# A change to a kernel

A Trainium2 kernel in raw Bass. Each change is traced through the code before it is run; then its result is given, and at the end why.

## The inputs

From the reference program:

~~~python
D_MODEL = 1024
BATCH = 1
SEQ = 512
DEPTH = 2
DEC_BATCH = 8
DEC_SEQ = 16
PAST_LEN = 1024
CHUNK = 64
N_EVEN = (DEPTH + 1) // 2
N_ODD = DEPTH // 2
H_A = 4
DK_A = 64
DV_A = 128
R_A = 16
GATE_NORM_A = 16.0
A_QK = H_A * DK_A
A_V = H_A * DV_A
H_B = 8
D_B = 64
B_W = H_B * D_B
BAND_CHUNKS = 8
WIN_B = BAND_CHUNKS * CHUNK
MAX_REL = 128
H_C = 16
D_C = 64
C_W = H_C * D_C
Q_BLOCK = 128
FOX_BIAS_INIT = 2.0
D_FF = 2816
EPS = 1e-6
E_IN = 2 * A_QK + 2 * A_V + R_A + 3 * B_W
O_IN = 3 * C_W + H_C
kernel_name = "hybrid_streaming_gla_band_fox_macaron"
_drawn_inputs = setup_inputs
def setup_inputs(seed: int = 0) -> dict:
    key = jax.random.key(seed)
    ks = iter(jax.random.split(key, 32))
    def nrm(shape, scale):
        return jax.random.normal(next(ks), shape, jnp.float32) * scale
    lb = min(WIN_B, PAST_LEN)
    return {
        "x_prompt": nrm((BATCH, SEQ, D_MODEL), 1.0),
        "x_sample": nrm((DEC_BATCH, DEC_SEQ, D_MODEL), 1.0),
        "state_gla": nrm((N_EVEN, DEC_BATCH, H_A, DK_A, DV_A), 0.5),
        "cache_band_k": nrm((N_EVEN, DEC_BATCH, lb, H_B, D_B), 1.0),
        "cache_band_v": nrm((N_EVEN, DEC_BATCH, lb, H_B, D_B), 1.0),
        "cache_fox_k": nrm((N_ODD, DEC_BATCH, PAST_LEN, H_C, D_C), 1.0),
        "cache_fox_v": nrm((N_ODD, DEC_BATCH, PAST_LEN, H_C, D_C), 1.0),
        "cache_fox_logf": jax.nn.log_sigmoid(FOX_BIAS_INIT + nrm((N_ODD, DEC_BATCH, PAST_LEN, H_C), 1.0)),
        "norm_g": 1.0 + nrm((DEPTH, 3, D_MODEL), 0.05),
        "ffn_w_gu": nrm((DEPTH, 2, D_MODEL, 2 * D_FF), D_MODEL ** -0.5),
        "ffn_w_down": nrm((DEPTH, 2, D_FF, D_MODEL), D_FF ** -0.5),
        "even_w_in": nrm((N_EVEN, D_MODEL, E_IN), D_MODEL ** -0.5),
        "gla_w_alpha_up": nrm((N_EVEN, R_A, A_QK), R_A ** -0.5),
        "gla_b_alpha": nrm((N_EVEN, A_QK), 0.1),
        "gla_norm_g": 1.0 + nrm((N_EVEN, DV_A), 0.05),
        "band_rel_bias": nrm((N_EVEN, H_B, 2 * MAX_REL + 1), 0.5),
        "even_w_out": nrm((N_EVEN, A_V + B_W, D_MODEL), (A_V + B_W) ** -0.5),
        "odd_w_in": nrm((N_ODD, D_MODEL, O_IN), D_MODEL ** -0.5),
        "fox_b_f": FOX_BIAS_INIT + nrm((N_ODD, H_C), 0.1),
        "odd_w_out": nrm((N_ODD, C_W, D_MODEL), C_W ** -0.5),
        "final_norm_g": 1.0 + nrm((D_MODEL,), 0.05),
    }
def setup_inputs(seed=0):
    import zlib
    import numpy as np
    out = dict(_drawn_inputs(seed))
    spreads = {}
    factors = {}
    for name, (base, spread) in spreads.items():
        noise = np.random.default_rng([zlib.crc32(name.encode()), seed]).standard_normal(out[name].shape)
        drawn = base * np.exp(spread * noise) if base else spread * noise
        out[name] = __import__('jax').numpy.asarray(drawn.astype(out[name].dtype))
    for name, factor in factors.items():
        out[name] = (out[name] * factor).astype(out[name].dtype)
    return out
~~~

## The kernel

This version passes the check below. Parts that the changes do not touch are left out, as marked.

~~~python
import numpy as np
import concourse.bass as bass
from concourse import mybir
from contextlib import ExitStack
F32 = mybir.dt.float32
F32R = mybir.dt.float32r
BF16 = mybir.dt.bfloat16
I32 = mybir.dt.int32
ALU = mybir.AluOpType
ACT = mybir.ActivationFunctionType
P = 128
D_MODEL, SEQ, DEC_BATCH, DEC_SEQ, PAST = 1024, 512, 8, 16, 1024
# ... lines 13 to 22 left out
H_B, H_C, DH = 8, 16, 64
SCALE = DH ** -0.5
EPS = 1e-6
SLAB = 16 * P
# ... lines 27 to 39 left out
def plan():
    out, slab, unit, norm, side = [], 0, 0, 0, 0
    for kind, index in (("ffn", 0), ("even", 0), ("ffn", 1), ("ffn", 2), ("odd", 0), ("ffn", 3)):
# ... lines 43 to 46 left out
        unit += 1 + (FFN_UNITS if kind == "ffn" else IN_UNITS + OUT_UNITS + sum(OWN_UNITS[kind].values()))
        norm += 1
    return out, slab, unit, norm
def trunk_program(nc, ins, outs):
    PLAN, _, UNITS, NORMS = plan()
    ctx = ExitStack()
    base = (nc.sbuf_base + 63) // 64 * 64
    at_x = base
    at_w = at_x + KT * T * 4
    at_a = at_w + 6 * SLAB * 4
    at_in = (at_a, at_a + 24 * T * 4)
    at_hid = (at_a + 16 * T * 4, at_a)
    at_xn, at_h = at_in[0], at_hid[0]
    at_g = at_a + 40 * T * 4
    at_acc = at_g + 4 * T * 4
    at_c = at_acc + T * 4
    def place(name, shape, dt, at):
        return nc.alloc_sbuf_tensor_at(name, shape, dt, offset=at)
    x_res = place("x_res", [P, KT, T], F32, at_x)
    xn = [(place(f"xn_hi{e}", [P, KT, T], F32R, at_in[e]), place(f"xn_lo{e}", [P, KT, T], F32R, at_in[e] + KT * T * 4))
          for e in range(2)]
    hid = [(place(f"h_hi{e}", [P, FF_A, T], F32R, at_hid[e]),
            place(f"h_lo{e}", [P, FF_A, T], F32R, at_hid[e] + FF_A * T * 4))
           for e in range(2)]
    first_squares = place("first_squares", [P, KT, T], F32, at_hid[0])
    y_out = place("y_out", [P, KT, T], F32, at_in[0])
    w_raw = place("w_raw", [P, 2, SLAB], F32, at_w)
    w_hi = place("w_hi", [P, 2, SLAB], F32R, at_w + 2 * SLAB * 4)
    w_lo = place("w_lo", [P, 2, SLAB], F32R, at_w + 4 * SLAB * 4)
    gate = place("gate", [P, 2, T], F32, at_g)
    prod = place("prod", [P, 2, T], F32, at_g + 2 * T * 4)
    sq_sum = place("sq_sum", [P, T], F32, at_acc)
    c_at = [at_c]
    def const(name, shape, dt=F32):
        size = int(np.prod(shape[1:])) * (2 if dt == BF16 else 4)
        t = place(name, shape, dt, c_at[0])
        c_at[0] += (size + 31) // 32 * 32
        return t
    ident = const("ident", [P, P])
    ones = const("ones", [P, P])
    mean_model = const("mean_model", [P, 1])
# ... lines 88 to 106 stand in the diff
    cum64 = const("cum64", [P, P])
    cum16 = const("cum16", [P, P])
    keep64 = const("keep64", [P, P])
    own_rows = const("own_rows", [P, DEC_BATCH])
    w_alpha = const("w_alpha", [R_A + 1, H_A * DK])
    head_gain = const("head_gain", [P, 1])
    chunk_last = const("chunk_last", [P, 2, 16])
    at_e = (c_at[0] + 63) // 64 * 64
    end = nc.sbuf_usable_end
    tile_b = T * 4
    inv_rms = place("inv_rms", [P, T], F32, at_e + 7 * tile_b)
    qa = place("qa", [P, 2, T], F32, at_h)
    ka = place("ka", [P, 2, T], F32, at_h + 2 * tile_b)
    ag = place("ag", [P, 4, T], F32, at_h + 4 * tile_b)
    va = place("va", [P, TT, 512], F32, at_h + 8 * tile_b)
    qb = place("qb", [P, 4, T], F32, at_h + 12 * tile_b)
    kb = place("kb", [P, 4, T], F32, at_h + 16 * tile_b)
    vb = place("vb", [P, TT, 512], F32, at_h + 20 * tile_b)
    ls_tmp = place("ls_tmp", [P, TT * 256], F32, at_g)
    decay = place("decay", [P, 2, T], F32, at_g)
    o_head = place("o_head", [P, H_A, T], F32, at_g)
    ar = place("ar", [R_A + 1, T], F32, at_e)
    log_a = place("log_a", [P, TT * 256], F32, at_e + tile_b)
    e_cum = place("e_cum", [P, 2, T], F32, at_e + 3 * tile_b)
    qa1 = place("qa1", [P, 2, T], F32, at_e + tile_b)
    k_in = place("k_in", [P, 2, T], F32, at_e + 5 * tile_b)
    assert at_e + 7 * tile_b <= end
    sq_head = place("sq_head", [P, T], F32, at_e)
    diag_a = place("diag_a", [P, 2, TT, P], F32, at_e + 5 * tile_b)
    o_tmp = place("o_tmp", [P, T], F32, at_e + 7 * tile_b)
    assert at_e + 8 * tile_b <= end
    att = place("att", [P, TT, 512], F32, at_xn)
    k_own = place("k_own", [P, DEC_BATCH, 256], F32, at_xn + 10240)
    s_hist = place("s_hist", [P, 9, 2, P], F32, at_xn + 18432)
    k_tok = place("k_tok", [P, TT, 256], F32, at_g + 2 * tile_b)
    s_dec = place("s_dec", [P, DEC_BATCH, 2, P], F32, at_xn + 32768)
    RING = 5
    kv_ring = [place(f"kv_ring{r}", [P, 4, 512], F32, at_w + r * SLAB * 4) for r in range(RING)]
    p_s = place("p_s", [P, 2, 2, SEQ], F32, at_w + RING * SLAB * 4)
    def attention_tiles(tag, at_prompt, at_sample, cols):
        t = {}
        t["p_bias"] = place(tag + "_p_bias", [P, 2, 2, SEQ], F32, at_prompt)
        t["p_pt"] = place(tag + "_p_pt", [P, 2, 2, SEQ], F32, at_prompt + 8192)
        t["s_pt"] = place(tag + "_s_pt", [P, cols], F32, at_prompt + 16384)
        assert at_prompt + 16384 + cols * 4 <= end
        t["s_s"] = [place(f"{tag}_s_s{u}", [P, cols], F32, at_sample + u * cols * 4) for u in range(2)]
# ... lines 153 to 158 stand in the diff
    qc = place("qc", [P, KT, T], F32, at_hid[1])
    kc = place("kc", [P, KT, T], F32, at_hid[1] + KT * tile_b)
    vc = place("vc", [P, TT, D_MODEL], F32, at_hid[1] + 2 * KT * tile_b)
    clf = place("clf", [P, 8, P], F32, at_e)
    after_w = place("after_w", [P, 1024], F32, at_e + 4096)
    c_after = place("c_after", [P, 1024], F32, at_e + 8192)
    upto_w = place("upto_w", [P, SEQ], F32, at_e + 12288)
    lf_tok = place("lf_tok", [P, TT, H_C], F32, at_e + 14336)
    logit = place("logit", [H_C, T], F32, at_g)
    lf = place("lf", [H_C, T], F32, at_g + tile_b)
    lf_tmp = place("lf_tmp", [H_C, T], F32, at_g + 2 * tile_b)
    neg_f = place("neg_f", [H_C, T], F32, at_g + 3 * tile_b)
    ps = ctx.enter_context(nc.psum_tensor("ps", [P, 8, 512], F32))
    def unit_ap(u):
        return ps[:, 2 * u:2 * u + 2, 0:HALF]
    def flat(bank, n, cols):
        return ps[:, bank:bank + n, :].rearrange("p b c -> p (b c)")[:, 0:cols]
    def halves(ap):
        return ap.rearrange("p (a c) -> p a c", a=2)
    def tile_of(t, j):
        if isinstance(j, int):
            return halves(t[:, j, :])
        return t[:, bass.ds(j, 1), :].rearrange("p o (a c) -> p (o a) c", a=2)
    def row_of(t, j, lo=0, hi=None):
        if isinstance(j, int):
            return t[:, j, lo:hi]
        return t[:, bass.ds(j, 1), lo:hi].rearrange("p o c -> p (o c)")
    made = {}
    def sem(name):
        if name not in made:
            made[name] = ctx.enter_context(nc.semaphore(name))
        return made[name]
    x_loaded = [sem(f"x_loaded{i}") for i in range(KT // 2)]
    gains_loaded, consts_loaded = sem("gains_loaded"), sem("consts_loaded")
    raw_loaded = [sem("raw_loaded0"), sem("raw_loaded1")]
    hi_done, lo_done = sem("hi_done"), sem("lo_done")
    half_loaded, half_hi, half_lo = sem("half_loaded"), sem("half_hi"), sem("half_lo")
# ... lines 196 to 208 left out
    def load_slabs(sp, ph, kind, first, count, n0, fresh=0, given=0):
# ... lines 210 to 216 left out
        with sp.Fori(fresh // 2, count // 2) as i:
# ... lines 218 to 224 left out
    def hi_next(i, step, u, n0, units_before, cols=SLAB):
# ... lines 226 to 230 left out
    def lo_next(pool, n, slot, cols=SLAB):
# ... lines 232 to 236 left out
        last = None
# ... lines 238 to 251 left out
    def rs_chain(dve, src, c0, cols, done0):
# ... lines 253 to 258 left out
        for _ in range(3):
# ... lines 260 to 353 left out
    def ffn_segments(ph):
# ... lines 355 to 357 left out
        for kind, count, per in (("up_a", FF_A, 2), ("down_a", KT, 1), ("up_b", FF_B, 2), ("down_b", KT, 1)):
            segs.append((kind, count, per, n, q))
            n += count
            q += count * per
        return segs
    def next_cols(kind, u):
        return SLAB if u % 4 == 3 else P * (FF_A if kind == "down_a" else FF_B)
    def ffn_pe(pe, ph):
# ... lines 366 to 368 left out
        for kind, count, per, n0, q0 in ffn_segments(ph):
            if kind.startswith("up"):
# ... lines 371 to 391 left out
                with pe.Fori(1 if kind == "up_a" else 0, count // 2) as i:
# ... lines 393 to 397 left out
            else:
                kts = FF_A if kind == "down_a" else FF_B
                hb = h0 + (0 if kind == "down_a" else FF_A)
                with pe.Fori(0, count // 4) as i:
# ... lines 402 to 407 left out
    def ffn_act(act, ph):
# ... lines 409 to 412 left out
        for kind, count, per, n0, q0 in ffn_segments(ph):
            if kind.startswith("up"):
# ... lines 415 to 425 left out
                with act.Fori(1 if kind == "up_a" else 0, count // 2) as i:
                    for u in range(2):
                        body(i, u, (i * 2 + u) * 2 + q0)
            else:
# ... lines 430 to 438 left out
                if last_ph and kind == "down_b":
                    for s in range(count):
                        body(0, s, 8, s < count - 1)
                else:
                    with act.Fori(0, count // 4) as i:
                        for u in range(4):
                            body(i, u, 4)
    def ffn_pool(pool, ph):
# ... lines 447 to 449 left out
        for kind, count, per, n0, q0 in ffn_segments(ph):
            last = ph is PLAN[-1] and kind == "down_b"
            if last:
                for s in range(count - 1):
                    lo_next(pool, n0 + s + 1, (n0 + s + 1) % 2, next_cols(kind, s))
                continue
            if kind.startswith("down"):
                with pool.Fori(0, count // 4) as i:
# ... lines 458 to 461 left out
            with pool.Fori(0, count // 2) as i:
# ... lines 463 to 469 left out
    def ffn_dve(dve, ph):
# ... lines 471 to 473 left out
        for kind, count, per, n0, q0 in ffn_segments(ph):
            if kind.startswith("up"):
# ... lines 476 to 494 left out
                with dve.Fori(1 if kind == "up_a" else 0, count // 2) as i:
                    for u in range(2):
                        body(i * 2 + u, u, q0 + 2 * u, q0 + 2 * u + 1)
            else:
# ... lines 499 to 502 left out
                with dve.Fori(0, count // 4) as i:
# ... lines 504 to 511 left out
    def mix_at(ph):
        q = ph["unit"]
        n = ph["slab"]
        own = sum(OWN_UNITS[ph["kind"]].values())
        return dict(small=(n, q), fm=(n + 1, q + 2), tok=(n + 1 + IN_SLABS, q + 2 + 2 * IN_SLABS + own),
                    out=(n + 1 + IN_SLABS + TOK_SLABS, q + 1 + IN_UNITS + own))
    def fm_unit(ph, s):
        return ph["unit"] + 2 + sum(n for at_, n in OWN_UNITS[ph["kind"]].items() if at_ <= s)
    def fm_runs(ph):
        cuts = [2] + [at_ for at_ in OWN_UNITS[ph["kind"]] if 2 < at_ < IN_SLABS] + [IN_SLABS]
        return list(zip(cuts, cuts[1:]))
    def proj_pe(pe, ph, own):
        m, r = mix_at(ph), ph["norm"]
        x_hi, x_lo = xn[ph["side"]]
        n0, q = m["small"]
# ... lines 527 to 581 left out
    def proj_act(act, ph, own):
        m = mix_at(ph)
        n0, q0 = m["small"]
# ... lines 585 to 598 left out
    def out_act(act, ph):
        n0, q0 = mix_at(ph)["out"]
        r = ph["norm"] + 1
        (band if ph["kind"] == "even" else fox).slab_space(act, (n0 + 1) % 2)
# ... lines 603 to 620 left out
    def proj_dve(dve, ph, small, fm_tiles, tok_dst, own):
        norm_dve(dve, ph["norm"], ph["unit"])
        m = mix_at(ph)
        small(m["small"][1] % 4)
# ... lines 625 to 633 left out
        n0, q0 = m["tok"]
        for s in range(TOK_SLABS):
            dst = tok_dst(s)
            for tt in range(TT):
                dve.wait_ge(unit_ready, q0 + 4 * s + (1, 2, 4)[tt // 2])
                ins_ = nc.vector.tensor_scalar(out=dst[:, tt, :], in0=ps[:, (2 * q0 + tt) % 8, 0:256],
                                               scalar1=rs[1][:, tt:tt + 1], scalar2=None, op0=ALU.mult)
                if tt in (1, 3, 4):
                    ins_.then_inc(unit_free, 2 if tt == 4 else 1)
    def out_dve(dve, ph):
        n0, q0 = mix_at(ph)["out"]
        r = ph["norm"] + 1
        clear_sum(dve)
        with dve.Fori(0, KT // 4) as i:
            for u in range(4):
                s = i * 4 + u
                add_dve(dve, s, s + q0, (q0 + u) % 4, 1.0)
                dve.wait_ge(unit_free, s + (q0 + 1))
                split_dve(dve, r, s, KT * r, ph["next_side"])
                acc_dve(dve, s, u, (KT * r, SQ_STEPS * r))
    BAND_ORDER = dict(
        pe=("sS0", "sTa0 S0 sTc0 sVa0 S1 sS1 T0 sVc0 T1 S2 sX0 sTa1 T2 V0 S3 T3 sTc1 sVa1 T4 sS0+ T5 V1 sVc1 T6 V2 sX1 "
                   "T7 V3"),
        act=("sE0", "sCa0 sCc0 E0 E1 E2 C0 E3 C1 sE1 sH0 E4 C2 sCa1 E5 C3 sCc1 E6 C4 E7 C5 C6 W C7 sE0+ sH1 H"),
        dve=("sM0", "M0 M1 R0 M2 R1 M3 sM1 sO0 R2 M4 R3 M5 sL0 R4 M6 R5 M7 R6 R7 sM0+ sO1 sL1 L"),
        pool=("sQ0", "sQ1 sQ0+ N0 N1 N2 N3 N4 N5 N6 N7"))
    FOX_ORDER = dict(
        pe=("sS0", "sTa0 sTb0 S0 sTc0 S1 sS1 T0 S2 T1 sVa0 T2 sVb0 sTa1 sVc0 T3 sTb1 S3 sX0 sTc1 V0 T4 V1 sS0+ T5 sVa1 "
                   "T6 sVb1 T7 V2 sVc1 V3 sX1"),
        act=("sE0", "sCa0 sCb0 E0 sCc0 E1 E2 E3 C0 C1 sE1 E4 C2 E5 C3 sCa1 sCb1 sH0 sCc1 E6 C4 E7 C5 C6 W C7 sE0+ H "
                    "sH1"),
        dve=("sM0", "M0 M1 R0 R1 M2 M3 R2 sM1 M4 R3 M5 sO0 R4 R5 M6 M7 sL0 R6 R7 sM0+ sO1 L sL1"),
        pool=("sQ0", "sQ1 N0 N1 N2 N3 sQ0+ N4 N5 N6 N7"))
    class Attention:
        def __init__(self, tag, pairs, cached, q, k, v, out0, out, masked, order, tiles, loads):
            self.pairs, self.cached, self.q, self.k, self.v, self.out0 = pairs, cached, q, k, v, out0
# ... lines 670 to 675 stand in the diff
            two = lambda n: [s(n + "0"), s(n + "1")]
            self.bias_loaded, self.logits_ready, self.max_step = two("bias_loaded"), s("logits_ready"), s("max_step")
# ... lines 678 to 683 stand in the diff
            self.sprobs_ready, self.spt_ready, self.spt_copied = s("sprobs_ready"), s("spt_ready"), s("spt_copied")
            self.sk_used, self.sv_used, self.so_ready = s("sk_used"), s("sv_used"), s("so_ready")
            self.sinv_done, self.so_scaled = s("sinv_done"), s("so_scaled")
            self.sot_ready, self.sot_hi, self.sot_lo = s("sot_ready"), s("sot_hi"), s("sot_lo")
        def stream(self, n):
# ... lines 689 to 715 stand in the diff
            head, order = self.order[eng]
            for i in range(-1, self.pairs):
                for name in [f"{h}+" for h in head.split()] if i < 0 else order.split():
                    it = i + 1 if name.endswith("+") else i
                    name = name.rstrip("+")
                    if it == self.pairs or (name == "W" and i < self.pairs - 1):
                        continue
                    stage, arg = (name[:2], name[2:]) if name[0] == "s" else (name[:1], name[1:])
                    if stage[0] == "s":
                        pieces[stage](2 * it + int(arg[-1]), *arg[:-1])
                    else:
                        pieces[stage](it, *([int(arg)] if arg else []))
        def ring_wait(self, sp, c):
            if c >= RING:
# ... lines 730 to 742 stand in the diff
            for hh in range(2):
                sp.dma_start(self.tiles["p_bias"][:, i % 2, hh, :], self.loads["prompt_bias"](i, hh)
                             ).then_inc(self.bias_loaded[i % 2], 16)
        def load_sample_bias(self, sp, n):
            if n >= 2:
                sp.wait_ge(self.spt_ready, len(self.parts) * (n - 1))
            for cols, src in self.loads["sample_bias"](n):
                sp.dma_start(self.tiles["s_s"][n % 2][:, cols], src).then_inc(self.sbias_loaded[n % 2], 16)
        def sp(self, sp, keys_given, values_given):
            if self.chunks == 1:
                self.load_sample_bias(sp, 0)
                self.load_prompt_bias(sp, 0)
            self.load_sample_bias(sp, 1)
            self.load_prompt_bias(sp, 1)
            keys, values = (1, 0) if self.chunks == 2 else (3, 1)
            for n in range(self.units):
                if self.chunks == 2 and keys_given <= n + keys < self.units:
                    self.load_keys(sp, n + keys)
                if values_given <= n + values < self.units:
                    for ch in range(self.chunks):
                        self.load_values(sp, n + values, ch)
                if n + 2 < self.units:
                    self.load_sample_bias(sp, n + 2)
                if self.chunks == 1 and n + keys < self.units:
                    self.load_keys(sp, n + keys)
                if n % 2 == 1 and n + 3 < self.units:
                    self.load_prompt_bias(sp, (n + 3) // 2)
        def pe(self, pe):
            parts = self.parts
            steps = len(parts)
            p_bias, p_pt, s_pt, qz_s, s_s, s_o = (self.tiles[t] for t in ("p_bias", "p_pt", "s_pt", "qz_s", "s_s", "s_o"))
            def logits(i, it):
                g, n, cols = 8 * i + 2 * it, P * (it + 1), slice(it * P, (it + 1) * P)
                if g:
                    pe.wait_ge(self.max_step, g)
                for hh in range(2):
                    rows = slice(64 * hh, 64 * hh + 64)
                    last = nc.tensor.matmul(ps[:, hh, 0:n], self.q[rows, i, cols], self.k[rows, i, 0:n], start=True,
                                            stop=not self.masked)
                    if not self.masked:
                        last.then_inc(self.logits_ready, 1)
                if self.masked:
                    for hh in range(2):
                        nc.tensor.matmul(ps[:, hh, n - P:n], ident_b[:, :], causal_b[:, :], start=False,
                                         stop=True).then_inc(self.logits_ready, 1)
            def turn_probs(i, l):
                g, it, hh = 8 * i + l, l // 2, l % 2
                pe.wait_ge(self.scaled, g + 1)
                if g:
                    pe.wait_ge(self.pt_copied, g)
                for jt in range(it + 1):
                    last = nc.tensor.transpose(ps[:, 2, jt * P:(jt + 1) * P], p_s[:, hh, it % 2, jt * P:(jt + 1) * P],
                                               ident[:, :])
                last.then_inc(self.pt_ready, 1)
            def values(i, it):
                pe.wait_ge(self.pt_copied, 8 * i + 2 * it + 2)
                if i:
                    pe.wait_ge(self.ot_lo, i)
                for jt in range(it + 1):
                    for hh in range(2):
                        rows = slice(64 * hh, 64 * hh + 64)
                        last = nc.tensor.matmul(ps[rows, 3, it * P:(it + 1) * P],
                                                self.v[:, jt, i * P + 64 * hh:i * P + 64 * hh + 64],
                                                p_pt[:, hh, it % 2, jt * P:(jt + 1) * P], start=jt == 0, stop=jt == it)
                last.then_inc(self.o_ready, 1)
            def s_logits(n):
                b, g = self.stream(n)
                pe.wait_ge(self.sqz_done, n + 1)
                if n:
# ... lines 812 to 822 stand in the diff
                                     own_causal_b[:, 112 - b * DEC_SEQ:112 - b * DEC_SEQ + P], start=True, stop=False)
                for p in range(4):
                    last = nc.tensor.matmul(ps[32 * p:32 * p + 32, bank, 0:P], qz_s[:, n % 2, p, :],
                                            self.k[:, 4 * g + p, SEQ:T], start=not self.masked, stop=True)
                last.then_inc(self.slogits_ready, 1)
            def s_turn_probs(n, part):
                pe.wait_ge(self.sprobs_ready, n + 1)
                t0, count = parts[part]
                for j in range(count):
                    last = nc.tensor.transpose(ps[:, 4 + t0 // 4, j * P:(j + 1) * P],
                                               s_s[n % 2][:, (t0 + j) * P:(t0 + j + 1) * P], ident[:, :])
                last.then_inc(self.spt_ready, 1)
            def s_values(n, part):
                b, g = self.stream(n)
# ... lines 837 to 844 stand in the diff
                    for p in range(4):
# ... lines 846 to 852 stand in the diff
                last.then_inc(self.so_ready if part == "c" else self.sv_used, 1)
            def s_turn_out(n):
                pe.wait_ge(self.so_scaled, n + 1)
                nc.tensor.transpose(ps[:, 7, P:2 * P], s_o[:, :], ident[:, :]).then_inc(self.sot_ready, 1)
            self.run("pe", dict(S=logits, T=turn_probs, V=values, sS=s_logits, sT=s_turn_probs, sV=s_values,
                                sX=s_turn_out))
        def act(self, act, first_slab):
            parts = self.parts
            steps = len(parts)
            p_pt, s_pt, s_s = (self.tiles[t] for t in ("p_pt", "s_pt", "s_s"))
            def exps(i, l):
                it, hh, n = l // 2, l % 2, P * (l // 2 + 1)
                act.wait_ge(self.max_step, 8 * i + l + 1)
                nc.scalar.activation(p_s[:, hh, it % 2, 0:n], p_s[:, hh, it % 2, 0:n], ACT.Exp, bias=neg_max[:, l:l + 1],
                                     scale=-1.0, accum_out=row_sum[:, l:l + 1]).then_inc(self.probs_ready, 1)
            def copy_probs(i, l):
                it, hh, n = l // 2, l % 2, P * (l // 2 + 1)
                act.wait_ge(self.pt_ready, 8 * i + l + 1)
                if 4 * i + it >= 2:
                    act.wait_ge(self.o_ready, 4 * i + it - 1)
                nc.scalar.activation(p_pt[:, hh, it % 2, 0:n], ps[:, 2, 0:n], ACT.Copy).then_inc(self.pt_copied, 1)
            def out_hi(i):
                act.wait_ge(self.o_ready, 4 * i + 4)
                nc.scalar.activation(self.o_hi[:, i + self.out0, 0:SEQ], ps[:, 3, 0:SEQ],
                                     ACT.Copy).then_inc(self.ot_hi, 1)
            def s_exps(n):
                act.wait_ge(self.smax_step, n + 1)
                tile = s_s[n % 2][:, 0:self.cached + P]
                nc.scalar.activation(tile, tile, ACT.Exp, bias=s_neg_max[:, n % 2:n % 2 + 1], scale=-1.0,
                                     accum_out=s_row_sum[:, n % 2:n % 2 + 1]).then_inc(self.sprobs_ready, 1)
            def s_copy_probs(n, part):
                act.wait_ge(self.spt_ready, steps * n + list(parts).index(part) + 1)
                if part == "a" and n:
                    act.wait_ge(self.so_ready, n)
                t0, count = parts[part]
                nc.scalar.activation(s_pt[:, t0 * P:(t0 + count) * P], ps[:, 4 + t0 // 4, 0:count * P],
                                     ACT.Copy).then_inc(self.spt_copied, 1)
# ... lines 890 to 902 left out
        def pool(self, pool):
            qz_s = self.tiles["qz_s"]
            pool.wait_ge(masks_cast, 5)
            def s_queries(n):
# ... lines 907 to 910 left out
                nc.gpsimd.tensor_tensor(out=qz_s[:, n % 2, :, :].rearrange("p j (h i) -> p j h i", h=2),
                                        in0=frames.unsqueeze(2).broadcast_to([P, 4, 2, DEC_SEQ]),
                                        in1=own_head[:, :].unsqueeze(1).unsqueeze(3).broadcast_to([P, 4, 2, DEC_SEQ]),
# ... lines 914 to 921 left out
        def dve(self, dve):
            p_bias, s_s, s_o = (self.tiles[t] for t in ("p_bias", "s_s", "s_o"))
            def maxes(i, l):
# ... lines 925 to 931 left out
                b0 = self.loads["bias_cols"](it)
# ... lines 933 to 943 left out
            def s_maxes(n):
# ... lines 945 to 947 left out
                nc.vector.memset(s_marks[:, u:u + 1], 0.0)
                nc.vector.tensor_tensor_reduce(out=s_s[u][:, 0:cols], in0=s_s[u][:, 0:cols], in1=flat(4, 3, cols),
                                               scale=-1.0, scalar=-LOWEST, op0=ALU.add, op1=ALU.min,
                                               accum_out=s_neg_max[:, u:u + 1]).then_inc(self.smax_step, 1)
            def s_scale_out(n):
                u = n % 2
                dve.wait_ge(self.sprobs_ready, n + 1)
                nc.vector.reciprocal(s_row_inv[:, u:u + 1], s_row_sum[:, u:u + 1]).then_inc(self.sinv_done, 1)
                dve.wait_ge(self.sinv_done, n + 1)
                dve.wait_ge(self.so_ready, n + 1)
                nc.vector.tensor_scalar(out=s_o[:, :], in0=ps[:, 7, 0:P], scalar1=s_row_inv[:, u:u + 1],
# ... lines 959 to 967 left out
        def finished(self, eng):
            eng.wait_ge(self.ot_lo, self.pairs)
            eng.wait_ge(self.sot_lo, 2 * self.units)
    PB_COPIES = 8
    p_bias_dram = nc.dram_tensor("p_bias_dram", (H_C, PB_COPIES, SEQ), F32, kind="Internal").ap()
    s_bias_dram = nc.dram_tensor("s_bias_dram", (P, DEC_SEQ, PAST + P), F32, kind="Internal").ap()
    band = Attention(
        "band", H_B // 2, WIN, qb, kb, vb, 4, xn[0], False, BAND_ORDER, band_tiles,
        dict(keys=lambda n, ch: ins["band_kc"][n], values=lambda n, ch: ins["band_vc"][n],
             prompt_bias=lambda i, hh: ins["band_bias"][i, :, hh, :], bias_cols=lambda it: 384 - P * it,
             sample_bias=lambda n: [(slice(0, WIN + P), ins["band_bias_s"][n])]))
    fox = Attention(
        "fox", H_C // 2, PAST, qc, kc, vc, 0, xn[1], True, FOX_ORDER, fox_tiles,
        dict(keys=lambda n, ch: ins["fox_kc"][n % 2, n // 2, :, 4 * ch:4 * ch + 4, :],
             values=lambda n, ch: ins["fox_vc"][n % 2, n // 2, :, 4 * ch:4 * ch + 4, :],
# ... lines 983 to 1135 left out
    def gla_among_dve(dve, ph, j):
# ... lines 1137 to 1148 left out
        elif j == 8:
# ... lines 1150 to 1152 left out
            for ft in range(2):
                for lo, hi, n, at_ in spans:
                    src = decay[:, ft, lo:hi].rearrange("p (c i) -> p c i", i=n)[:, :, n - 1]
                    nc.vector.tensor_copy(chunk_last[:, ft, at_:at_ + 8], src).then_inc(g_last, 1)
        elif j == 9:
            dve.wait_ge(g_last, 4)
            dve.wait_ge(g_exp, 2)
            for ft in range(2):
                for lo, hi, n, at_ in spans:
                    nc.vector.tensor_tensor(
                        out=decay[:, ft, lo:hi].rearrange("p (c i) -> p c i", i=n),
                        in0=decay[:, ft, lo:hi].rearrange("p (c i) -> p c i", i=n),
                        in1=chunk_last[:, ft, at_:at_ + 8].unsqueeze(2).broadcast_to([P, 8, n]),
# ... lines 1166 to 1263 left out
    f_ls, f_lf, f_loaded, f_scratch = (sem("fgate_" + n) for n in ("ls", "lf", "loaded", "scratch"))
    def fgate_pe(pe, ph, s):
# ... lines 1266 to 1268 left out
        if s == 4:
            pe.wait_ge(unit_free, q - 3)
            pe.wait_ge(f_lf, 1)
            for tt in range(TT):
                last = nc.tensor.transpose(ps[:, bank(0), tt * H_C:(tt + 1) * H_C], lf[:, tt * P:(tt + 1) * P],
                                           ident[0:H_C, 0:H_C])
            last.then_inc(unit_ready, 1)
        elif s == 6:
# ... lines 1277 to 1279 left out
            for tt in range(TT - 1):
                nc.tensor.matmul(ps[0:H_C, b, tt * P:SEQ], lf_tok[:, tt, :], upto_w[:, 0:SEQ - tt * P],
                                 start=tt == 0, stop=tt == TT - 2)
            nc.tensor.matmul(ps[0:H_C, b + 1, 0:P], lf_tok[:, TT - 1, :], keep16[:, :], start=True,
# ... lines 1284 to 1302 left out
    def fgate_dve(dve, ph, j):
# ... lines 1304 to 1307 left out
        elif j == 8:
            q = fm_unit(ph, 4) + 8 - 1
            dve.wait_ge(unit_ready, q + 1)
            nc.vector.tensor_copy(lf_tok[:, :, :].rearrange("p t h -> p (t h)"),
                                  ps[:, 2 * (q % 4), 0:TT * H_C]).then_inc(unit_free, 1)
        elif j == 12:
            q = fm_unit(ph, 6) + 12 - 2
            dve.wait_ge(unit_ready, q + 1)
            nc.vector.tensor_scalar(out=neg_f[:, :], in0=flat(2 * (q % 4), 2, T)[0:H_C], scalar1=-1.0, scalar2=None,
# ... lines 1317 to 1321 left out
    consts = [(ident, "ident"), (ones, "ones"), (mean_model, "mean_model"), (mean_head, "mean_head"),
              (cum64, "cum64"), (cum16, "cum16"), (keep64, "keep64"), (keep16, "keep16"),
              (own_rows, "own_rows"), (w_alpha, "w_alpha"), (head_gain, "head_gain"), (bias_f, "bias_f"),
# ... lines 1325 to 1327 left out
    def _(sp):
        sp.dma_start(gains[:, :], ins["gains"]).then_inc(gains_loaded, 16)
        src, width = slab_src(PLAN[0], "up_a", 0)
        for k in range(0, KT, 2):
            sp.dma_start(x_res[:, k:k + 2, :], ins["x"][:, k:k + 2, :]).then_inc(x_loaded[k // 2], 16)
            if k == 0:
                sp.dma_start(w_raw[:, 0, 0:SLAB // 2], src[:, 0:SLAB // 2]).then_inc(half_loaded, 16)
                sp.dma_start(w_raw[:, 0, SLAB // 2:], src[:, SLAB // 2:]).then_inc(raw_loaded[0], 16)
        for dst, name in consts:
            sp.dma_start(dst[tuple(slice(None) for _ in dst.shape)], ins[name]).then_inc(consts_loaded, 16)
        for ph in PLAN:
            if ph["kind"] == "ffn":
                for kind, count, per, n0, q0 in ffn_segments(ph):
                    first = FF_A if kind == "up_b" else 0
                    load_slabs(sp, ph, kind, first, count, n0, fresh=2 if n0 == 0 else 0, given=1 if n0 == 0 else 0)
                continue
            m = mix_at(ph)
            small_load(sp, ph)
            load_slabs(sp, ph, "in", 0, 4, m["fm"][0])
            if ph["kind"] == "odd":
                sp.dma_start(clf[:, :, :], ins["fox_clogf"]).then_inc(f_loaded, 16)
                sp.dma_start(after_w[:, :], ins["after_w"]).then_inc(f_loaded, 16)
                sp.dma_start(upto_w[:, :], ins["upto_w"]).then_inc(f_loaded, 16)
                load_slabs(sp, ph, "in", 4, 6, m["fm"][0] + 4)
                early = D_MODEL * 3 // 4
                sp.wait_ge(unit_free, fm_unit(ph, 6) + 12)
                sp.dma_start(p_bias_dram, neg_f[:, 0:SEQ].unsqueeze(1).broadcast_to([H_C, PB_COPIES, SEQ])
                             ).then_inc(f_scratch, 16)
                for b in range(DEC_BATCH):
                    sp.dma_start(s_bias_dram[b * H_C:(b + 1) * H_C, :, PAST:],
                                 neg_f[:, SEQ:].unsqueeze(1).broadcast_to([H_C, DEC_SEQ, P])).then_inc(f_scratch, 16)
                half = DEC_SEQ // 2
                repeated = c_after[:, :].unsqueeze(1).broadcast_to([P, half, PAST])
                sp.dma_start(s_bias_dram[:, 0:half, 0:PAST], repeated).then_inc(f_scratch, 16)
                sp.dma_start(outs["fox_logf"], lf[:, :]).then_inc(logf_stored, 16)
                load_slabs(sp, ph, "in", 10, 2, m["fm"][0] + 10)
                sp.dma_start(s_bias_dram[:, half:, 0:PAST], repeated).then_inc(f_scratch, 16)
                sp.wait_ge(unit_free, m["tok"][1])
                sp.dma_start(outs["fox_k"], kc[:, :, :]).then_inc(kv_odd_stored, 16)
                sp.wait_ge(f_scratch, 16 * (3 + DEC_BATCH))
# ... lines 1368 to 1373 stand in the diff
                load_slabs(sp, ph, "in", 4, IN_SLABS + TOK_SLABS - 4, m["fm"][0] + 4)
            if ph["kind"] == "even":
                sp.wait_ge(unit_free, m["out"][1])
                sp.dma_start(s_dec[:, :, :, :], ins["state"]).then_inc(s_dec_loaded, 16)
                for n in (0, 1):
                    band.load_keys(sp, n)
                band.load_values(sp, 0, 0)
                band.load_keys(sp, 2)
                band.load_values(sp, 1, 0)
                sp.dma_start(outs["band_k"], kb[:, :, :]).then_inc(kv_even_stored, 16)
                sp.dma_start(outs["band_v"], vb[:, :, :]).then_inc(kv_even_stored, 16)
                sp.wait_ge(g_s, 4 * (SEQ // CHUNK))
                sp.dma_start(outs["p_state"], s_hist[:, SEQ // CHUNK, :, :]).then_inc(p_state_stored, 16)
                sp.wait_ge(g_sd, 4 * DEC_BATCH)
                sp.dma_start(outs["s_state"], s_dec[:, :, :, :]).then_inc(s_state_stored, 16)
                sp.wait_ge(g_olo, H_A)
                band.sp(sp, keys_given=3, values_given=2)
# ... lines 1391 to 1399 stand in the diff
        for k in range(0, KT, 2):
            sp.wait_ge(y_done, k + 2)
            sp.dma_start(outs["y"][:, k:k + 2, :], y_out[:, k:k + 2, :]).then_inc(y_stored, 16)
        sp.wait_ge(y_stored, 16 * KT // 2)
        sp.wait_ge(p_state_stored, 16)
        sp.wait_ge(s_state_stored, 16)
        sp.wait_ge(kv_even_stored, 32)
        sp.wait_ge(kv_odd_stored, 48)
        sp.wait_ge(logf_stored, 16)
    @block.gpsimd
    def _(pool):
        pool.wait_ge(half_hi, 1)
        half = slice(0, SLAB // 2)
        nc.gpsimd.tensor_tensor(out=w_lo[:, 0, half], in0=w_raw[:, 0, half], in1=w_hi[:, 0, half].bitcast(F32),
                                op=ALU.subtract).then_inc(half_lo, 1)
        pool.wait_ge(hi_done, 1)
        half = slice(SLAB // 2, SLAB)
        nc.gpsimd.tensor_tensor(out=w_lo[:, 0, half], in0=w_raw[:, 0, half], in1=w_hi[:, 0, half].bitcast(F32),
                                op=ALU.subtract).then_inc(lo_done, 1)
        for ph in PLAN:
            if ph["kind"] == "ffn":
                ffn_pool(pool, ph)
            else:
                proj_pool(pool, ph)
                if ph["kind"] == "even":
                    gla_pool(pool, ph)
                    pool.wait_ge(g_olo, H_A)
                    pool.wait_ge(s_state_stored, 16)
                    band.pool(pool)
                else:
                    pool.wait_ge(unit_free, mix_at(ph)["out"][1])
                    pool.wait_ge(f_scratch, 16 * (3 + DEC_BATCH))
                    pool.wait_ge(logf_stored, 16)
                    fox.pool(pool)
                out_pool(pool, ph, band if ph["kind"] == "even" else fox)
    @block.scalar
    def _(act):
        act.wait_ge(half_loaded, 16)
        nc.scalar.activation(w_hi[:, 0, 0:SLAB // 2], w_raw[:, 0, 0:SLAB // 2], ACT.Copy).then_inc(half_hi, 1)
        act.wait_ge(raw_loaded[0], 16)
        nc.scalar.activation(w_hi[:, 0, SLAB // 2:], w_raw[:, 0, SLAB // 2:], ACT.Copy).then_inc(hi_done, 1)
# ... lines 1441 to 1443 left out
        for ph in PLAN:
# ... lines 1445 to 1452 left out
            else:
# ... lines 1454 to 1457 left out
                fox.act(act, lambda: out_first(act, ph, fox))
# ... lines 1459 to 1461 left out
    def _(dve):
# ... lines 1463 to 1476 left out
        nc.vector.memset(own_head[:, :], 0.0).then_inc(masks_cast, 1)
        dve.wait_ge(masks_cast, 4)
        nc.vector.memset(own_head[0:64, 0:1], 1.0)
        nc.vector.memset(own_head[64:P, 1:2], 1.0).then_inc(masks_cast, 1)
        for ph in PLAN:
# ... lines 1482 to 1501 left out
            else:
                def take_logits(unit):
                    nc.vector.tensor_tensor(out=halves(logit[:, :]), in0=unit_ap(unit)[0:H_C],
                                            in1=halves(inv_rms[0:H_C, :]), op=ALU.mult).then_inc(unit_free, 1)
                    dve.wait_ge(unit_free, ph["unit"] + 2)
                    nc.vector.tensor_scalar(out=logit[:, :], in0=logit[:, :], scalar1=bias_f[:, 0:1], scalar2=None,
# ... lines 1508 to 1513 left out
                fox.dve(dve)
# ... lines 1515 to 1518 left out
    def _(pe):
        for ph in PLAN:
# ... lines 1521 to 1529 left out
            else:
                proj_pe(pe, ph, lambda s: fgate_pe(pe, ph, s))
                pe.wait_ge(unit_free, mix_at(ph)["out"][1])
                fox.pe(pe)
                out_pe(pe, ph, fox.finished)
# ... lines 1535 to 1537 left out
def _layout(i):
# ... lines 1539 to 1544 left out
    out["w_up"] = gu.transpose(0, 4, 2, 3, 1, 5).reshape(4, D_FF // P, P, SLAB)
# ... lines 1546 to 1549 left out
    def fm(w):
        return w.reshape(KT, P, -1, 2, P).transpose(2, 1, 3, 0, 4).reshape(-1, P, SLAB)
    def tok(w):
        return w.reshape(KT, P, -1, 256).transpose(2, 1, 0, 3).reshape(-1, P, SLAB)
# ... lines 1554 to 1565 left out
    out["bias_f"] = a["fox_b_f"].reshape(H_C, 1)
# ... lines 1567 to 1575 left out
    out["fox_clogf"] = a["cache_fox_logf"][0].reshape(DEC_BATCH, 8, P, H_C).transpose(2, 1, 0, 3).reshape(P, 8, P)
# ... lines 1577 to 1604 left out
_OUTS = {"y": (P, KT, T), "p_state": (P, 2, P), "s_state": (P, DEC_BATCH, 2, P), "band_k": (P, 4, T),
         "band_v": (P, TT, 512), "fox_k": (P, KT, T), "fox_v": (P, TT, D_MODEL), "fox_logf": (H_C, T)}
def kernel(**inputs):
# ... lines 1608 to 1611 left out
    ins = {k: nc.dram_tensor("in_" + k, v.shape, mybir.dt.from_np(v.dtype), kind="ExternalInput").ap()
# ... lines 1613 to 1626 left out
    fkp, fks = split(frames(got["fox_k"], D_MODEL), (H_C, DH))
    fvp, fvs = split(tok(got["fox_v"], D_MODEL), (H_C, DH))
    flp, fls = split(got["fox_logf"].T, (H_C,))
# ... lines 1630 to 1634 left out
~~~

## The check

Each version is built for the chip and then run in the instruction-level simulator with its race detector on. The run must end, and the outputs must be finite and agree with the reference within bounds. A version can fail by a data race, a semaphore race, a deadlock, NaN or inf, wrong values, a read of memory that it has not written, or a refusal by the build. The simulator fills memory that was never written with NaN and refuses most reads of bytes that still belong to an earlier tile.

## Change 1, to the kernel above

~~~diff
--- before.py
+++ after.py
@@ -88,19 +88,19 @@
     mean_head = const("mean_head", [P, 1])
     gains = const("gains", [P, (NORMS + 1) * KT])
     keep16 = const("keep16", [P, P])
-    bias_f = const("bias_f", [H_C, 1])
+    small = const("small", [P, 8])
+    own_head, bias_f = small[:, 0:2], small[0:H_C, 2:3]
     ident_b = const("ident_b", [P, P], BF16)
     causal_b = const("causal_b", [P, P], BF16)
     own_causal_b = const("own_causal_b", [P, 240], BF16)
     causal = place("causal", [P, P], F32, at_g + 2 * T * 4)
     own_causal = place("own_causal", [P, 240], F32, at_g + 2 * T * 4 + P * 4)
     rs = [const(f"rs{i}", [P, 20]) for i in range(4)]
-    own_head = const("own_head", [P, 2])
     neg_max = const("neg_max", [P, 8])
     row_sum = const("row_sum", [P, 8])
     row_inv = const("row_inv", [P, 8])
-    s_neg_max, s_row_sum, s_row_inv, s_marks = (
-        const(n, [P, 2]) for n in ("s_neg_max", "s_row_sum", "s_row_inv", "s_marks"))
+    s_stats = const("s_stats", [P, 8])
+    s_neg_max, s_row_sum, s_row_inv, s_marks = (s_stats[:, 2 * i:2 * i + 2] for i in range(4))
     marks = const("marks", [P, 8])
     at_dead = (c_at[0] + 63) // 64 * 64
     c_at[0] = at_dead
@@ -153,6 +153,8 @@
         t["qz_s"] = place(tag + "_qz_s", [P, 2, 4, 32], F32, at_sample + 9216)
         t["s_o"] = place(tag + "_s_o", [P, P], F32, at_sample + 10240)
         return t
+    first_keys = [place(f"first_keys{ch}", [P, 4, 512], F32, at_dead + 8192 + ch * SLAB * 4) for ch in range(2)]
+    assert at_dead + 8192 + 2 * SLAB * 4 <= end
     assert at_g + 10752 <= at_c
     band_tiles = attention_tiles("band", at_e, at_g, WIN + P)
     fox_tiles = attention_tiles("fox", at_dead, at_g, PAST + P)
@@ -670,6 +672,7 @@
             self.o_hi, self.o_lo = out
             self.masked, self.order, self.tiles, self.loads = masked, order, tiles, loads
             self.chunks = cached // 512
+            self.apart = 1 if self.chunks == 2 else 0
             self.units = 2 * pairs
             self.parts = {"a": (0, 4), "c": (4, 1)} if self.chunks == 1 else {"a": (0, 4), "b": (4, 4), "c": (8, 1)}
             s = lambda n: sem(f"{tag}_{n}")
@@ -678,6 +681,7 @@
             self.probs_ready, self.inv_done, self.scaled = s("probs_ready"), s("inv_done"), s("scaled")
             self.pt_ready, self.pt_copied, self.o_ready = s("pt_ready"), s("pt_copied"), s("o_ready")
             self.ot_hi, self.ot_lo = s("ot_hi"), s("ot_lo")
+            self.first_loaded = s("first_loaded")
             self.ring_loaded = [s(f"ring_loaded{r}") for r in range(RING)]
             self.sbias_loaded = two("sbias_loaded")
             self.sqz_done, self.slogits_ready, self.smax_step = s("sqz_done"), s("slogits_ready"), s("smax_step")
@@ -689,27 +693,29 @@
             return (n // 2, n % 2) if self.chunks == 2 else (n, 0)
         def chunk_of(self, n, ch, values):
             if values:
-                return self.chunks * min(2 * n + 2, 2 * self.units - 1) + ch
-            return self.chunks * max(2 * n - 1, 0) + ch
+                return self.chunks * (min(2 * n + 2, 2 * self.units - 1) - self.apart) + ch
+            return self.chunks * (max(2 * n - 1, 0) - self.apart) + ch
         def place_of(self, n, ch, values):
             c = self.chunk_of(n, ch, values)
-            return c % RING, 16 * (c // RING + 1)
+            if c < 0:
+                return first_keys[ch], self.first_loaded, 16 * (ch + 1)
+            return kv_ring[c % RING], self.ring_loaded[c % RING], 16 * (c // RING + 1)
         def chunk_used(self, eng, c):
-            at_, ch = divmod(c, self.chunks)
+            at_, ch = divmod(c + self.chunks * self.apart, self.chunks)
             if at_ == 0 or (at_ % 2 == 1 and at_ < 2 * self.units - 1):
                 eng.wait_ge(self.sk_used, self.chunks * ((at_ + 1) // 2) + ch + 1)
             else:
                 n = self.units - 1 if at_ == 2 * self.units - 1 else at_ // 2 - 1
                 eng.wait_ge(self.sv_used, self.chunks * n + ch + 1)
         def slab_space(self, eng, slot):
-            last = 2 * self.chunks * self.units - 1
+            last = self.chunks * (2 * self.units - self.apart) - 1
             for r in (2 + slot, 4 if slot == 0 else None):
                 if r is not None:
                     self.chunk_used(eng, last - (last - r) % RING)
             if slot == 1:
                 eng.wait_ge(self.pt_ready, 8 * self.pairs)
         def first_slabs_space(self, sp):
-            last = 2 * self.chunks * self.units - 1
+            last = self.chunks * (2 * self.units - self.apart) - 1
             for r in (0, 1):
                 self.chunk_used(sp, last - (last - r) % RING)
         def run(self, eng, pieces):
@@ -730,13 +736,13 @@
                 self.chunk_used(sp, c - RING)
         def load_keys(self, sp, n):
             for ch in range(self.chunks):
-                r, _ = self.place_of(n, ch, False)
+                tile, loaded, _ = self.place_of(n, ch, False)
                 self.ring_wait(sp, self.chunk_of(n, ch, False))
-                sp.dma_start(kv_ring[r][:, :, :], self.loads["keys"](n, ch)).then_inc(self.ring_loaded[r], 16)
+                sp.dma_start(tile[:, :, :], self.loads["keys"](n, ch)).then_inc(loaded, 16)
         def load_values(self, sp, n, ch):
-            r, _ = self.place_of(n, ch, True)
+            tile, loaded, _ = self.place_of(n, ch, True)
             self.ring_wait(sp, self.chunk_of(n, ch, True))
-            sp.dma_start(kv_ring[r][:, :, :], self.loads["values"](n, ch)).then_inc(self.ring_loaded[r], 16)
+            sp.dma_start(tile[:, :, :], self.loads["values"](n, ch)).then_inc(loaded, 16)
         def load_prompt_bias(self, sp, i):
             if i >= 2:
                 sp.wait_ge(self.max_step, 8 * (i - 1))
@@ -812,11 +818,11 @@
                     pe.wait_ge(self.spt_copied, steps * n)
                 bank = 4 + self.chunks
                 for ch in range(self.chunks):
-                    r, loaded = self.place_of(n, ch, False)
-                    pe.wait_ge(self.ring_loaded[r], loaded)
+                    tile, loaded, count = self.place_of(n, ch, False)
+                    pe.wait_ge(loaded, count)
                     for p in range(4):
                         last = nc.tensor.matmul(ps[32 * p:32 * p + 32, 4 + ch, 0:512], qz_s[:, n % 2, p, :],
-                                                kv_ring[r][:, p, :], start=True, stop=True)
+                                                tile[:, p, :], start=True, stop=True)
                     last.then_inc(self.sk_used, 1)
                 if self.masked:
                     nc.tensor.matmul(ps[:, bank, 0:P], ident_b[:, :],
@@ -837,8 +843,8 @@
                 pe.wait_ge(self.spt_copied, steps * n + list(parts).index(part) + 1)
                 t0, count = parts[part]
                 if part != "c":
-                    r, loaded = self.place_of(n, t0 // 4, True)
-                    pe.wait_ge(self.ring_loaded[r], loaded)
+                    tile, loaded, count_loaded = self.place_of(n, t0 // 4, True)
+                    pe.wait_ge(loaded, count_loaded)
                 if part == "a" and n:
                     pe.wait_ge(self.sot_lo, 2 * n)
                 for j in range(count):
@@ -846,7 +852,7 @@
                         if part == "c":
                             v = self.v[:, TT - 1, (4 * g + p) * P:(4 * g + p + 1) * P]
                         else:
-                            v = kv_ring[r][:, j, p * P:(p + 1) * P]
+                            v = tile[:, j, p * P:(p + 1) * P]
                         last = nc.tensor.matmul(ps[32 * p:32 * p + 32, 7, 0:P],
                                                 s_pt[:, (t0 + j) * P + 32 * p:(t0 + j) * P + 32 * p + 32], v,
                                                 start=part == "a" and j == 0, stop=part == "c")
@@ -1368,6 +1374,7 @@
                 sp.wait_ge(logf_stored, 16)
                 fox.load_prompt_bias(sp, 0)
                 fox.load_sample_bias(sp, 0)
+                fox.load_keys(sp, 0)
                 sp.wait_ge(unit_free, m["tok"][1] + 3 * 4)
                 sp.dma_start(outs["fox_v"][:, :, 0:early], vc[:, :, 0:early]).then_inc(kv_odd_stored, 16)
             else:
@@ -1391,9 +1398,8 @@
                 band.first_slabs_space(sp)
             else:
                 sp.wait_ge(unit_free, m["out"][1])
-                fox.load_keys(sp, 0)
+                fox.load_keys(sp, 1)
                 sp.dma_start(outs["fox_v"][:, :, early:], vc[:, :, early:]).then_inc(kv_odd_stored, 16)
-                fox.load_keys(sp, 1)
                 fox.sp(sp, keys_given=2, values_given=0)
                 fox.first_slabs_space(sp)
             load_slabs(sp, ph, "out", 0, 4, m["out"][0])
~~~

### Trace

**Step 1. Inventory.**
- Constants: `own_head` and `bias_f` become slices of `small`. The four `s_*` statistics become slices of `s_stats`. `at_dead` moves.
- `first_keys`: two tiles at `at_dead + 8192`, 8192 bytes each, with an assert against `end`.
- `self.apart` is 1 for fox and 0 for band. A new semaphore `first_loaded` is added per tag.
- `chunk_of`, `place_of`, `chunk_used`, `slab_space` and `first_slabs_space` shift fox numbering by one position.
- `load_keys`, `load_values`, `s_logits` and `s_values` use the returned tile, semaphore and count.
- SP: `fox.load_keys(sp, 0)` moves before the `fox_v` store. `fox.load_keys(sp, 1)` moves ahead of the second `fox_v` store.

**Step 2. Packed constants.** `own_head` is columns 0:2 and `bias_f` is rows 0:16 of column 2. The memsets of `own_head` cover only columns 0 and 1, so they miss the DMA'd bias column. The `consts` loop slices by `dst.shape`, which an access pattern also carries. `s_stats` columns 0:2, 2:4, 4:6 and 6:8 are disjoint. All slices start at partition 0 on 4-byte boundaries, and the later slices of slices keep the same two dimensions. The parameter `small` of `proj_dve` only shadows the tensor locally. This hunk is sound.

**Step 3. Space in bytes.** T = 640 and KT = 8. `at_w` = base + 20480; `at_a` = base + 69632; `at_g` = base + 172032; `at_c` = base + 184832. Constants up to `at_dead`: ident 512, ones 512, two means 64, gains 224, `keep16` 512, small 32, `ident_b` 256, `causal_b` 256, `own_causal_b` 480, rs 384, three statistics 96, `s_stats` 32, marks 32. The sum is 3392. So `at_dead` = base + 188224, already a multiple of 64 past base, and `first_keys` ends at base + 212800. Usable space of about 208 KiB leaves little room past those 212800 bytes. The packing freed exactly 128 bytes. `nc.sbuf_base` is not printed, so this is tight but no printed line refuses it.

**Step 4. What lies under `first_keys` when it is written?** The range is `at_dead` + 8192 to + 24576. The dead constants total 2752, so `at_e` = `at_dead` + 2752.
- `after_w` is 6848..10944, `c_after` 10944..15040, `upto_w` 15040..17088, `lf_tok` 17088..17408, `inv_rms` 20672..23232.
- SP reads of `c_after` end with `sp.wait_ge(f_scratch, 16 * (3 + DEC_BATCH))` = 176, matching 1 + 8 + 1 + 1 transfers.
- `upto_w` and `lf_tok` are read by PE for the forget-gate unit, whose release precedes `unit_free` at `fm_unit(ph, 6) + 12`.
- `inv_rms` scales the logits and presumably the feature tiles. Could a tile still be pending? SP already passed `sp.wait_ge(unit_free, m["tok"][1])`, which covers every unit before the token projection. The printed token loop scales by `rs[1]`, not `inv_rms`.

The printed readers are closed; the feature-tile lines are left out.

**Step 5. Fox tiles overlapping the same bytes.** `p_pt` is +8192..16384 and `s_pt` +16384..20992. Does ACT overwrite keys before PE reads them? `copy_probs` waits on `pt_ready` and `s_copy_probs` on `spt_ready`. Both are raised by PE transposes issued after `sS0`, and the Trainium skill's TensorE page states that matmuls start and complete in program order. `p_bias` ends at +8192, so neither of its slots touches the keys. Later `inv_rms` writes belong to the next norm, after fox.

**Step 6. Ring numbering, fox, 16 units.**
- Keys 0: c = -2, -1, sent to `first_keys`. Keys 1: 0, 1. Values 0: 2, 3. Keys 2: 4, 5. Values 1: 6, 7.
- Load of c = 5 waits for chunk 0: `divmod(2, 2)` = (1, 0), so `sk_used` ≥ 3. That is the first chunk of keys 1, since keys 0 still makes two increments.
- Load of c = 7 waits for chunk 2: (2, 0), so `sv_used` ≥ 1, values 0 chunk a.
- Middle, n = 8: keys at position 14, c = 28, 29; slot 3 and count 16 × 6 = 96 for c = 28.
- End: keys 15 are 56, 57; values 14 are 58, 59; values 15 are 60, 61. `last` = 2 × 31 − 1 = 61. Ring slots 0 and 1 end with 60 and 61, slot 2 with 57 (`sk_used` ≥ 32), slot 3 with 58, slot 4 with 59 (`sv_used` ≥ 30).

Band has `apart` 0 and keeps its old values.

**Step 7. SP order and deadlock.** Keys 1 goes to slots 0 and 1, in `w_raw`, only after `unit_free` ≥ `m["out"][1]`. In `fox.sp`, n = 0 loads values 0 into slots 2 and 3, then n = 1 loads keys 2. Chunk 5 needs only `sS1`; PE reaches it after `sVa0`, whose values have been requested. No cycle forms.

**Step 8. The completion count of `first_loaded`.** `load_keys(sp, 0)` runs:
- ch 0: `sp.dma_start(tile...)` into `first_keys[0]`, `.then_inc(loaded, 16)`.
- ch 1: the same into `first_keys[1]`, on the same semaphore. `ring_wait` does nothing for c = -2 and -1, so both are in flight together.

PE in `s_logits(0)` takes `16 * (ch + 1)`: it waits for 16, reads `first_keys[0]`, then waits for 32 and reads `first_keys[1]`. Can 16 be reached without DMA 0 being complete? The Trainium skill's DMA page says each engine posts its own +1, completion is not FIFO per issuing engine, and two in-flight DMAs sharing one semaphore can satisfy a first-count wait with a mixture. Nine increments from the first and seven from the second suffice.

Could another wait cover it? Before `sS0` PE waits on `unit_free` and `sqz_done`. Pool raises the latter after `unit_free`, `f_scratch` and `logf_stored`. SP waits on none of `first_loaded` either. Nothing orders the first transfer's landing against the read. The ≥ 32 wait is exact for both, but comes after the ch 0 matmuls.

**Step 9. Contrast with other loads.** The old route gave keys 0 chunks 0 and 1 separate `ring_loaded` semaphores, with a reuse guarded by `chunk_used`. `x_loaded` is likewise one per transfer, and `kv_even_stored` and `f_scratch` are waited for at their full totals on SP. The wait at 16 of 32 therefore introduces a new ambiguity.

**Step 10. Weighing.** Placement, ring arithmetic and SP order hold. Space is tight but appears deliberately made. The fault is the wait for 16 on `first_loaded` with 32 increments outstanding. It is structural in the program, whatever the timing. A data race on `first_keys[0]` is its consequence, and a race detector should name the semaphore first. Values may well be right in simulated time, since the load is issued early. The forecast is a semaphore race.

Verdict before the run: it fails with a semaphore race (chance of passing: 17 in 100).

### Result

The version failed with a semaphore race.

~~~text
SemaphoreRace: PE (I-14369) waits for semaphore $176 fox_first_loaded >= 16, which can be met by SP (I-784) (incremented it to 16) and also by SP (I-785) (incremented it to 32): on hardware the wait may pass after either.
~~~

## Trying a fix

Step 8 found it: I-784 and I-785 are the two DMAs of `fox.load_keys(sp, 0)`, and `fox_first_loaded >= 16` (I-14369) is PE's wait for `ch` 0. Both channels must wait for the full 32; `place_of` alone sets that count, and this needs no further semaphore.

~~~diff
--- before.py
+++ after.py
@@ -699,5 +699,5 @@
             c = self.chunk_of(n, ch, values)
             if c < 0:
-                return first_keys[ch], self.first_loaded, 16 * (ch + 1)
+                return first_keys[ch], self.first_loaded, 16 * self.chunks
             return kv_ring[c % RING], self.ring_loaded[c % RING], 16 * (c // RING + 1)
         def chunk_used(self, eng, c):
~~~

For fox, `16 * self.chunks` is 32, exactly the two loads' total, and nothing increments `first_loaded` afterwards, so neither PE wait can be met by a mixture. SP issues both loads without waiting for PE, so no cycle arises. Addresses and ring counts stay. Steps 5 to 7 hold. The remaining risk is a data race that this fault hid, from a left-out reader of the bytes under `first_keys`, such as `inv_rms`; a pass is likely. Chance of passing: 90 in 100.

The patched version passed the check.

The run confirms a wait that covers both transfers; the patched version was not run on a chip. The patch cures the fault but adds more order than needed: the matmuls on `first_keys[0]` now wait for `first_keys[1]` too, and that overlap is given up. "Both channels must wait for the full 32" is false: a semaphore per chunk would do. "Steps 5 to 7 hold" is false for step 7's "PE reaches it after `sVa0`".

## Why change 1 failed

The Trainium skill's DMA page gives the rule: each engine adds its own +1, so two DMAs in flight on one semaphore can fill the first count before the first has landed. Before the change each chunk had its own `ring_loaded` semaphore. By that page a chip is exposed too: the matmuls on `first_keys[0]` could read bytes that have not landed. The load is issued early, but nothing orders its landing before that read (not run on a chip).

The trace in hindsight. The verdict before the first run was right, and step 8 decided it.

Step 7 is false where it says of `sS1` "PE reaches it after `sVa0`". In `FOX_ORDER` the PE string runs "S1 sS1 T0 S2 T1 sVa0", so `sS1` comes before `sVa0`. Of the ring loads it needs only keys 1, requested before `fox.sp`, and no cycle follows.

The byte sums, ring numbers and final counts recompute as written. Step 3 left the base address open and step 4 the feature-tile readers of `inv_rms`. The patched version keeps this placement and passed, which settles that the build accepts the space and that the check finds no race there.

To carry over. Where loads share a semaphore, check whether two DMAs can be in flight on it while a consumer waits for less than their total. Give each such load its own semaphore, wait for the full total before reading either, or order the later load after the wait for the earlier one or after the increments which that wait counts.
